# A change to a kernel

A Trainium2 kernel in raw Bass. Each change is traced through the code before it is run; then its result is given, and at the end why.

## The inputs

From the reference program:

~~~python
D_MODEL = 1024
BATCH = 1
SEQ = 1024
DEPTH = 2
N_EVEN = (DEPTH + 1) // 2
N_ODD = DEPTH // 2
LRU_WIDTH = 512
LRU_BLOCKS = 8
LRU_BLOCK = LRU_WIDTH // LRU_BLOCKS
LRU_CONV = 4
LRU_C = 8.0
MLA_HEADS = 8
Q_LORA = 256
KV_LORA = 128
QK_NOPE = 64
QK_ROPE = 32
V_HEAD = 64
ROPE_THETA = 10000.0
Q_BLOCK = 128
EVEN_IN = 2 * LRU_WIDTH + Q_LORA + KV_LORA + QK_ROPE
EVEN_MIX = LRU_WIDTH + MLA_HEADS * V_HEAD
M_HEADS = 4
M_QK = 128
M_V = 256
M_CHUNK = 64
GATE_CAP = 15.0
ODD_IN = 2 * M_HEADS * M_QK + 2 * M_HEADS * M_V + 2 * M_HEADS
ODD_MIX = M_HEADS * M_V
D_FF = 2816
FFN_CONV = 3
EPS = 1e-6
kernel_name = "hybrid_rglru_mla_mlstm_convffn"
~~~

The reference program's inputs, by name, type and shape:

~~~text
x: float32 [1, 1024, 1024]
positions: int32 [1, 1024]
e_norm_g: float32 [1, 1024]
e_w_in: float32 [1, 1024, 1440]
e_lru_conv_w: float32 [1, 4, 512]
e_lru_conv_b: float32 [1, 512]
e_lru_w_a: float32 [1, 8, 64, 64]
e_lru_b_a: float32 [1, 8, 64]
e_lru_w_x: float32 [1, 8, 64, 64]
e_lru_b_x: float32 [1, 8, 64]
e_lru_lambda: float32 [1, 512]
e_q_norm_g: float32 [1, 256]
e_w_qb: float32 [1, 256, 768]
e_kv_norm_g: float32 [1, 128]
e_w_kvb: float32 [1, 128, 1024]
e_w_out: float32 [1, 1024, 1024]
o_norm_g: float32 [1, 1024]
o_w_in: float32 [1, 1024, 3080]
o_b_igate: float32 [1, 4]
o_b_fgate: float32 [1, 4]
o_out_norm_g: float32 [1, 1024]
o_w_out: float32 [1, 1024, 1024]
f_norm_g: float32 [2, 1024]
f_w_up: float32 [2, 1024, 5632]
f_conv_w: float32 [2, 3, 5632]
f_conv_b: float32 [2, 5632]
f_w_down: float32 [2, 2816, 1024]
final_norm_g: float32 [1024]
~~~

## The kernel

This version passes the check below. Parts that the changes do not touch are left out, as marked.

~~~python
from contextlib import ExitStack
import numpy as np
import concourse.bass as bass
from concourse import mybir
ALU = mybir.AluOpType
ACT = mybir.ActivationFunctionType
F32 = mybir.dt.float32
F32R = mybir.dt.float32r
I32 = mybir.dt.int32
AX_X = mybir.AxisListType.X
P = 128
D = 1024
S = 1024
HALF = 512
KT = D // P
# ... lines 16 to 18 left out
LRU_T = LRU_W // P
# ... lines 20 to 29 left out
FT = D_FF // P
FG = FT // 2
RING = 4
STAGE = 2
# ... lines 34 to 41 left out
PLAIN = 8
# ... lines 43 to 56 left out
NPAR = _n
# ... lines 58 to 68 left out
        self.eng, self.sem, self.n, self.shift = eng, sem, 0, 0
    def link(self, ins):
        ins.then_inc(self.sem, 1)
        self.n += 1
        self.eng.wait_ge(self.sem, self.shift + self.n)
# ... lines 74 to 85 left out
def build(nc, wt, xt, pos, par, con, wqb, wkvb, wlru, wg, spill, out):
    with ExitStack() as ctx:
# ... lines 88 to 90 left out
        def sem(name):
            if name not in sems:
                sems[name] = ctx.enter_context(nc.semaphore(name))
            return sems[name]
# ... lines 95 to 110 left out
        pars = at("pars", c0, [P, NPAR])
# ... lines 112 to 114 left out
        cw = at("cw", c0, [P, 2, 8])
# ... lines 116 to 153 left out
        upg = at("upg", f1, [P, S + 2])
        upv = at("upv", f1 + 4 * KB + 32, [P, S + 2])
        cvg = at("cvg", f1 + 8 * KB + 64, [P, S])
        h1 = f1 + 12 * KB + 64
        hid_hi = at("hid_hi", h1, [P, 2, S], F32R)
        hid_lo = at("hid_lo", h1 + 8 * KB, [P, 2, S], F32R)
        cvv = at("cvv", h1 + 8 * KB, [P, 2, S])
# ... lines 161 to 228 left out
        ps = psum("ps", [P, 8, HALF])
        halves = [slice(s * HALF, (s + 1) * HALF) for s in range(2)]
        w_landed = [sem(f"w_landed{n}") for n in range(STAGE)]
        w_hi, w_ready, w_used = sem("w_hi"), sem("w_ready"), sem("w_used")
        x_in = [sem(f"x_in{k}") for k in range(KT)]
        x_second = [sem(f"x_second{k}") for k in range(KT)]
        half_done = sem("half_done")
        def block_hi(q):
            return whi[:, 2 + q % 4 // 2, q % 2 * HALF:(q % 2 + 1) * HALF]
        def block_lo(q):
            return wlo[:, 2 + q % 4 // 2, q % 2 * HALF:(q % 2 + 1) * HALF]
        stage_free = [sem(f"stage_free{n}") for n in range(STAGE)]
        block = ctx.enter_context(nc.Block())
        @block.sync
        def _(sp):
            sp.dma_start(pars[:], par).then_inc(sem("pars_in"), 16)
            def load(t, n, round_):
                if n is not None:
                    sp.wait_ge(w_ready, n)
                sp.dma_start(stage[:, round_, :], wt[bass.ds(t * P, P), :]).then_inc(w_landed[round_], 16)
# ... lines 249 to 260 left out
            def block_load(t, r, used):
                sp.wait_ge(stage_free[r], used)
                sp.dma_start(stage[:, r, :], wt[bass.ds(t * P, P), :]).then_inc(w_landed[r], 16)
            def mlp_loads(L, t0):
                u = 0 if L == "F0" else STAGE_USES
                sp.wait_ge(w_ready, t0 + PLAIN)
                sp.dma_start(stage[:, 0, :], wt[bass.ds((t0 + PLAIN) * P, P), :]).then_inc(w_landed[0], 16)
                sp.dma_start(stage[:, 1, :], wt[bass.ds((t0 + PLAIN + 1) * P, P), :]).then_inc(w_landed[1], 16)
# ... lines 269 to 292 left out
        def _(pool):
            def split(r, landed, hi_count, used):
                slot, st = r % RING, r % STAGE
                pool.wait_ge(w_landed[st], landed)
                if used is not None:
                    pool.wait_ge(w_used, used)
# ... lines 299 to 301 left out
            def rest(r, hi_count):
                slot, st = r % RING, r % STAGE
                pool.wait_ge(w_hi, hi_count)
                nc.gpsimd.tensor_tensor(wlo[:, slot, :], stage[:, st, :], whi[:, slot, :].bitcast(F32),
                                        ALU.subtract).then_inc(w_ready, 1)
# ... lines 307 to 313 left out
            def block_rest(L, q, c, src):
                pool.wait_ge(sem(L + "b_hi"), q + 1)
                nc.gpsimd.tensor_tensor(block_lo(c), src, block_hi(c).bitcast(F32), ALU.subtract
                                        ).then_inc(sem(L + "b_ready"), 1)
            def up_blocks(L, sg, sv, landed, i, q, c):
# ... lines 319 to 322 left out
                nc.gpsimd.tensor_tensor(s3_tmp[:, :], a11, a21, ALU.subtract).then_inc(sem(L + "b_sum"), 1)
# ... lines 324 to 326 left out
                pool.wait_ge(sem(L + "b_ready"), q + 1)
                nc.gpsimd.tensor_tensor(a11, a21, a11, ALU.subtract).then_inc(sem(L + "b_sum"), 1)
# ... lines 329 to 334 left out
                pool.wait_ge(sem(L + "b_ready"), q + 6)
                pool.sem_inc(stage_free[sv], 1)
                nc.gpsimd.tensor_tensor(a12, a12, a11, ALU.subtract).then_inc(sem(L + "b_sum"), 1)
                pool.wait_ge(sem(L + "b_sum"), i * 4 + 4)
                block_rest(L, q + 6, c + 6, a12)
                pool.wait_ge(sem(L + "b_ready"), q + 7)
                pool.sem_inc(stage_free[sg], 1)
            def down_blocks(L, s0, s1, landed, q, c):
# ... lines 343 to 347 left out
                pool.wait_ge(sem(L + "b_ready"), q + 3)
                pool.sem_inc(stage_free[s0], 1)
                block_rest(L, q + 3, c + 3, stage_half(s1, 1))
                pool.wait_ge(sem(L + "b_ready"), q + 4)
# ... lines 352 to 356 left out
            def mlp_blocks(L, t0):
                landed = (t0 + PLAIN) // STAGE * 16 + 16
                pool.wait_ge(w_used, t0 + 6)
# ... lines 360 to 367 left out
                pool.sem_inc(w_hi, 3 * FT - PLAIN)
                pool.sem_inc(w_ready, 3 * FT - PLAIN)
# ... lines 370 to 431 left out
        def act_squares(act, name, ready, std_at=None):
            for n, (k, s) in enumerate(units(name)):
                ready(k, s)
                act_square(act, name, k, s, hT[:, k, :], scratch(name)[0])
                if n == std_at:
                    act_std(act, name, 0)
# ... lines 438 to 442 left out
        def act_round(act, name, std_0=False):
            if std_0:
                act_std(act, name, 0)
            for n in range(2 * KT):
# ... lines 447 to 449 left out
                nc.scalar.copy(ahi[:, n % KT, halves[n // KT]], norm_piece(name, n)).then_inc(sem("norm_hi"), 1)
        def dve_accumulate(dve, name, k, s):
# ... lines 452 to 454 left out
            squares, sums, _ = scratch(name)
# ... lines 456 to 464 left out
        def dve_norm(dve, ch, name, gain):
            work = [(n % KT, halves[n // KT]) for n in range(2 * KT)]
            def lo(n):
                k, tok = work[n]
                dve.wait_ge(sem("norm_hi"), nbase(name, "piece") + n + 1)
                nc.vector.tensor_tensor(alo[:, k, tok], norm_piece(name, n), ahi[:, k, tok].bitcast(F32),
                                        ALU.subtract).then_inc(sem("norm_ready"), 1)
# ... lines 472 to 486 left out
        def product3(bank, wcols, slot, rhs_k, k_first, k_last, tok):
            hi, lo = whi[:, slot, wcols], wlo[:, slot, wcols]
# ... lines 489 to 491 left out
        def m_tile(pe, t, slot, banks, evac=None, xn=None):
            pe.wait_ge(w_ready, t + 1)
            for s in range(2):
# ... lines 495 to 502 left out
                mm.then_inc(half_done if s == 0 else w_used, 1)
        def normed_tiles(pe, t, name, count=2):
            pe.wait_ge(w_ready, t + count)
            for s in range(2):
                for k in range(KT):
# ... lines 508 to 510 left out
                    for n in range(count):
                        mm = product3(ps[:, 2 * n + s, :], slice(k * P, (k + 1) * P), slot_of(t + n),
                                      (ahi[:, k, :], alo[:, k, :]), k == 0, k == KT - 1, halves[s])
                        if k == KT - 1:
                            mm.then_inc(half_done if s == 0 else w_used, 1)
# ... lines 516 to 524 left out
            return {"B11": kept(0, 0), "B21": kept(4, 0), "B22": kept(4, 1), "T1": kept(0, 1),
                    "T2": stored(5, 3), "T3": stored(0, 1), "T4": stored(4, 2)}[name]
        def pe_mlp(pe, L, t0, next_norm):
            up_read, added = sem(L + "up_read"), sem(L + "added")
            b_ready, b_used, ev, uv = (sem(L + n) for n in ("b_ready", "b_used", "ev", "uv"))
            def up(t, n, gv):
                m_tile(pe, t, slot_of(t), (2 * gv, 2 * gv + 1),
# ... lines 532 to 537 stand in the diff
                    pe.wait_ge(added, n + 1)
                    for j in range(2):
                        mm = product3(ps[:, 4 + n % 4, :], slice(m * P, (m + 1) * P), slot_of(t + j),
                                      (hid_hi[:, j, :], hid_lo[:, j, :]), j == 0, j == 1, halves[s])
                    mm.then_inc(sem(L + "down") if n < 2 * KT - 1 else w_used, 1 if n < 2 * KT - 1 else 2)
            def product(q, c, bank, rhs, first):
                pe.wait_ge(b_ready, q + 1)
                for k, (hi, lo) in enumerate(operand(rhs)):
                    wk = slice(k * P, (k + 1) * P)
                    nc.tensor.matmul(ps[:, bank, :], block_hi(c)[:, wk], hi, start=first and k == 0, stop=False,
                                     skip_group_check=True)
                    nc.tensor.matmul(ps[:, bank, :], block_hi(c)[:, wk], lo, start=False, stop=False,
                                     skip_group_check=True)
                    mm = nc.tensor.matmul(ps[:, bank, :], block_lo(c)[:, wk], hi, start=False, stop=(k == 3),
                                          skip_group_check=True)
                mm.then_inc(b_used, 1)
            def up_blocks(i, q, c, which, first=False):
# ... lines 555 to 562 left out
                pe.wait_ge(uv, i * 5 + 4)
# ... lines 564 to 566 left out
                pe.wait_ge(uv, i * 5 + 5)
                product(q + 3, c + 3, 3, "T1", True)
                pe.wait_ge(ev, i * 2 + 3)
                product(q + 4, c + 4, 0, "B21", False)
                if first:
                    pe.wait_ge(sem("t_lo"), t_count(L, "t4", 3))
                pe.wait_ge(uv, i * 5 + 7)
# ... lines 574 to 603 stand in the diff
                up_blocks(i + 1, q + 7, c + 7, ("hid", g * 4 + 2))
                down(g, q + 14, c + 14)
            normed_tiles(pe, t0, L + "n")
            for n in (1, 2):
                for gv in range(2):
                    up(t0 + 2 * n + gv, n, gv)
            first_down(t0 + 6)
            pe.wait_ge(up_read, 12)
            pair(1, 0, 0, 0, first=True)
            with pe.Fori(0, (FG - 3) // 2) as r:
                for j in range(2):
# ... lines 615 to 621 stand in the diff
        def half_base(t):
            n = t
            for a, b in ((T_L1_V, T_L1_V + 8),):
                n -= max(0, min(t, b) - a)
            for f in (T_FFN0, T_FFN1):
                if t >= f + 3 * FT:
                    n -= 3 * FT - 6
            return n
        def act_mlp(act, ch, L, t0, layer):
            hb = half_base(t0)
            b_used, ev, b_sum, b_hi = (sem(L + n) for n in ("b_used", "ev", "b_sum", "b_hi"))
            col = _cols[f"conv{layer}"]
            def stage_half(r, n):
                return stage[:, r, n * HALF:(n + 1) * HALF]
# ... lines 636 to 665 stand in the diff
            def round_piece(k, n, dst):
                nc.scalar.copy(dst, pieces[place(k, n)][:, :]).then_inc(sem("t_hi"), 1)
            def t3_hi(k):
                act.wait_ge(sem("t_sum"), t_base(L) + 4 * k + 2)
                round_piece(k, 1, rpieces[place(k, 0)][:, :])
            def block(q, c, src, sums=None, landed=None):
                if sums is not None:
                    act.wait_ge(b_sum, sums)
                if landed is not None:
                    act.wait_ge(w_landed[landed[0]], landed[1])
                nc.scalar.copy(block_hi(c), src).then_inc(b_hi, 1)
            def up_block(sg, landed, i, q, c, n):
                sv = 1 - sg
                if n == 0:
                    block(q, c, stage_half(sg, 0), landed=(sg, landed))
                elif n == 1:
                    block(q + 1, c + 1, stage_half(sg, 0), sums=i * 4 + 3)
                elif n == 2:
                    block(q + 2, c + 2, s3_tmp[:, :], sums=i * 4 + 1)
                elif n == 3:
                    block(q + 3, c + 3, stage_half(sv, 0), sums=i * 4 + 2)
                elif n == 4:
                    block(q + 4, c + 4, stage_half(sg, 1))
                elif n == 5:
                    block(q + 5, c + 5, stage_half(sv, 1), landed=(sv, landed))
                else:
                    block(q + 6, c + 6, stage_half(sg, 1), sums=i * 4 + 4)
            def down_block(s0, landed, q, c, n):
                r = s0 if n % 2 == 0 else 1 - s0
                block(q + n, c + n, stage_half(r, n // 2), landed=(r, landed))
            def snapshot(i, f, q):
                act.wait_ge(b_used, q + 1)
                act.wait_ge(sem(L + "conv"), f * 4 - 2)
                nc.scalar.copy(upg[:, 2 + HALF:2 + S], ps[:, 0, :]).then_inc(ev, 1)
            def first_quarter(q):
                act.wait_ge(b_used, q + 5)
                nc.scalar.copy(upg[:, 2:2 + HALF], ps[:, 0, :]).then_inc(ev, 1)
            def next_blocks(q, next_block):
                for n in range(4):
                    if n == 1:
                        first_quarter(q)
                    else:
                        act.wait_ge(b_used, q + 4 + n)
                    next_block(n)
            def up1(g, landed, i, q, c):
# ... lines 711 to 715 left out
                act.wait_ge(b_used, q + 2)
                up_block(0, landed, i, q, c, 5)
                first_tap(f, 0, 1, 1, 1, ("uv", i * 5 + 6))
                act.wait_ge(b_used, q + 3)
                up_block(0, landed, i, q, c, 6)
                hidden_half(f, 0, 1, 1)
            def up2(g, landed, i, q, c):
# ... lines 723 to 725 left out
                act.wait_ge(b_used, q + 1)
                up_block(1, landed, i, q, c, 4)
                first_tap(f, 1, 0, 1, 7, ("conv", f * 4 + 1))
                silu_half(f, 0)
                snapshot(i, f + 1, q)
                first_tap(f, 1, 1, 0, 7, ("conv", f * 4 + 2))
                act.wait_ge(b_used, q + 2)
                up_block(1, landed, i, q, c, 5)
                silu_half(f, 1)
                first_tap(f, 1, 1, 1, 1, ("uv", i * 5 + 6))
                act.wait_ge(b_used, q + 3)
                up_block(1, landed, i, q, c, 6)
                hidden_half(f, 1, 0, 7)
                hidden_half(f, 1, 1, 1)
            def pair(g, landed, i, q, c):
                up1(g, landed, i, q, c)
                next_blocks(q, lambda n: up_block(1, landed + 16, i + 1, q + 7, c + 7, n))
                up2(g, landed + 16, i + 1, q + 7, c + 7)
                next_blocks(q + 7, lambda n: down_block(0, landed + 32, q + 14, c + 14, n))
                act.wait_ge(ev, i * 2 + 6)
                first_tap(g * 2 + 2, 0, 0, 0, 7, ("uv", i * 5 + 15))
                first_tap(g * 2 + 2, 0, 0, 1, 1, ("hid", g * 4 + 4))
                silu_half(g * 2 + 2, 0)
                silu_half(g * 2 + 2, 1)
                act.wait_ge(b_used, q + 16)
                up_block(0, landed + 48, i + 2, q + 18, c + 18, 0)
                up_block(0, landed + 48, i + 2, q + 18, c + 18, 1)
                act.wait_ge(b_used, q + 18)
# ... lines 754 to 784 stand in the diff
                for j in range(2):
                    pair(r * 2 + (j + 1), r * 96 + (landed + 48 * j), r * 4 + 2 * j, r * 36 + 18 * j, 18 * j)
            n = FG - 3
            pair(n + 1, landed + 48 * n, 2 * n, 18 * n, 18 * n)
            n = FG - 2
# ... lines 790 to 801 stand in the diff
            first_tap(f, 1, 1, 1, 1, ("hid", f * 2 + 1))
            hidden_half(f, 1, 1, 1)
# ... lines 804 to 837 stand in the diff
                src = upg if gv == 0 else upv
                acc_, a = ps[:, bank, :], s * HALF
                def w(i):
                    return pars[:, bass.ds(f * 8 + (col + gv * 4 + i), 1)]
                dve.wait_ge(sem(L + "tap"), tap)
                ch.link(nc.vector.scalar_tensor_tensor(out=acc_, in0=src[:, a + 1:a + 1 + HALF], scalar=w(1), in1=acc_,
                                                       op0=ALU.mult, op1=ALU.add))
                nc.vector.scalar_tensor_tensor(out=cvg[:, halves[s]] if gv == 0 else acc_,
                                               in0=src[:, a + 2:a + 2 + HALF], scalar=w(2), in1=acc_,
                                               op0=ALU.mult, op1=ALU.add).then_inc(sem(L + "conv"), 1)
            def half_prod(f, s, bank, conv=None):
                dve.wait_ge(sem(L + "silu"), f * 2 + (1 + s))
                dve.wait_ge(sem(L + "conv"), f * 4 + (3 + s if conv is None else conv))
                nc.vector.tensor_tensor(ps[:, bank, :], cvg[:, halves[s]], ps[:, bank, :], ALU.mult
                                        ).then_inc(sem(L + "prod"), 1)
            def half_lo(f, j, s, bank):
                dve.wait_ge(sem(L + "hid_hi"), f * 2 + (1 + s))
# ... lines 855 to 861 stand in the diff
                dve.wait_ge(sem("t_sum"), t_base(L) + 4 * k + 1)
                nc.vector.tensor_tensor(x12, x22, x12, ALU.subtract).then_inc(sem("t_sum"), 1)
                dve.wait_ge(sem("t_sum"), t_base(L) + 4 * k + 2)
                nc.vector.tensor_tensor(x22, x22, t1, ALU.subtract).then_inc(sem("t_sum"), 1)
                dve.wait_ge(sem("t_sum"), t_base(L) + 4 * k + 3)
                nc.vector.tensor_tensor(x21, x21, x22, ALU.subtract).then_inc(sem("t_sum"), 1)
            def piece_lo(name, k, n, hi, out=None):
                dve.wait_ge(sem("t_hi"), t_count(L, name, k))
                dve.wait_ge(sem("t_sum"), t_base(L) + 4 * k + 4)
                nc.vector.tensor_tensor(rpieces[place(k, n)][:, :] if out is None else out, pieces[place(k, n)][:, :],
                                        hi.bitcast(F32), ALU.subtract).then_inc(sem("t_lo"), 1)
            def t3_lo(k):
                piece_lo("t3", k, 1, rpieces[place(k, 0)][:, :])
# ... lines 875 to 880 left out
            g0, g1 = upg[:, 2:2 + HALF], upg[:, 2 + HALF:2 + S]
            v0, v1 = upv[:, 2:2 + HALF], upv[:, 2 + HALF:2 + S]
            def mix(i, q, n):
                if n == 0:
                    dve.wait_ge(b_used, q + 2)
                    dve.wait_ge(ev, i * 2 + 3)
                    out, a, bank = g1, g1, 1
                elif n == 1:
                    dve.wait_ge(b_used, q + 3)
                    out, a, bank = v1, g1, 2
                elif n == 2:
                    dve.wait_ge(b_used, q + 4)
                    out, a, bank = v1, v1, 3
                elif n == 3:
                    dve.wait_ge(b_used, q + 6)
                    out, a, bank = v0, g1, 2
                else:
                    dve.wait_ge(b_used, q + 7)
                    out, a, bank = g1, g1, 3
                if n >= 1:
                    dve.wait_ge(uv, i * 5 + (5 + n))
                nc.vector.tensor_tensor(out, a, ps[:, bank, :], ALU.add).then_inc(uv, 1)
            def add(g, n, done, last=False):
# ... lines 904 to 907 left out
                nc.vector.tensor_tensor(h, h, ps[:, bank, :], ALU.add).then_inc(sem(L + "added"), 1)
            def up1(g, i, q, last=False):
# ... lines 910 to 917 left out
                dve.wait_ge(sem(L + "conv"), f * 4 + 4)
# ... lines 919 to 922 left out
            def up2(g, i, q):
# ... lines 924 to 928 left out
                taps(f, 1, 1, 1, tap_count(f, 4))
                columns(f + 2, 1)
                dve.wait_ge(sem(L + "conv"), f * 4 + 4)
                mix(i, q, 1)
                half_prod(f, 0, 7)
                half_prod(f, 1, 1)
                mix(i, q, 2)
                half_lo(f, 1, 0, 7)
                half_lo(f, 1, 1, 1)
            def pair(g, i, q):
# ... lines 939 to 944 left out
                for n in range(2 * KT):
                    if n in (3, 6):
                        taps(g * 2 + 2, 0, n // 3 - 1, (7, 1)[n // 3 - 1], tap_count(g * 2 + 2, n // 3))
                    if n == KT - 1:
                        done = (b_used, q + 16)
                    elif n == 2 * KT - 1:
                        done = (b_used, q + 18)
                    else:
                        done = (sem(L + "down"), (g - 1) * (2 * KT - 2) + (2 * KT - 1 + (n + 1 if n < KT else n)))
                    add(g, n, done)
            dve.sem_inc(sem(L + "added"), 4)
# ... lines 956 to 986 stand in the diff
                    t2_lo(n)
                elif n == 4:
                    t3_lo(3)
                elif n < 9:
                    t1_lo(n - 5)
                elif n < 13:
                    t4_lo(n - 9)
            with dve.Fori(0, (FG - 3) // 2) as r:
# ... lines 995 to 997 left out
            ch.leave((FG - 3) // 2)
            n = FG - 3
            pair(n + 1, 2 * n, 18 * n)
            n, g = FG - 2, FG - 1
            i, q, f = 2 * n, 18 * n, 2 * FG - 1
            up1(g, i, q, last=True)
            taps(f, 0, 0, 7, tap_count(f, 1))
            mix(i, q, 3)
            taps(f, 1, 0, 1, tap_count(f, 2))
            half_prod(f, 0, 1, 2)
            mix(i, q, 4)
            half_lo(f, 1, 0, 1)
            taps(f, 0, 1, 7, tap_count(f, 3))
            taps(f, 1, 1, 1, tap_count(f, 4))
            half_prod(f, 1, 1)
            half_lo(f, 1, 1, 1)
            for n in range(2 * KT):
                m, s = n % KT, n // KT
                add(g, n, (sem(L + "down"), (g - 1) * (2 * KT - 2) + (2 * KT - 1 + n + 1)) if n < 2 * KT - 1
# ... lines 1017 to 1023 stand in the diff
                for b in range(4):
                    m_tile(pe, i * 4 + (t0 + b), (t0 + b) % RING, (2 * (b % 2), 2 * (b % 2) + 1),
                           lambda s: pe.wait_ge(read, i * 8 + (2 * b + s + 1)),
                           ready if b == 0 else None)
        out_order = [(0, 0), (1, 0), (2, 0), (0, 1), (1, 1), (2, 1)] + [(m, s) for m in range(3, KT) for s in range(2)]
        out_reuses = {3: 0, 4: 1, 5: 3, 6: 4, 7: 5}
        def out_bank(m):
            return 2 * m if m < 3 else 2 * ((m - 3) % 2)
        def dve_mixed_out(dve, ch, t0, x_count, next_norm):
            hb = half_base(t0)
            for m, s in out_order:
                dve.wait_ge(x_in[m], x_count)
                if s == 0:
                    dve.wait_ge(half_done, hb + m + 1)
                else:
                    dve.wait_ge(w_used, t0 + m + 1)
# ... lines 1040 to 1044 left out
                elif m >= 3:
                    dve_accumulate(dve, next_norm, m - 1, s)
            dve_diagonal(dve, ch, next_norm, 0, scratch(next_norm)[2])
        def dve_out(dve, ch, L, t0, x_count, next_norm):
            hb = half_base(t0)
            for m in range(KT):
                dve.wait_ge(x_in[m], x_count)
                for s in range(2):
                    if s == 0:
                        dve.wait_ge(half_done, hb + m + 1)
                    else:
                        dve.wait_ge(w_used, t0 + m + 1)
# ... lines 1057 to 1062 left out
        def _(pe):
            pe.sem_inc(sem("yt"), 1)
            pe.sem_inc(sem("o"), 2)
            def raw_tiles():
                lag = 8
                for n in range(2 * KT + lag):
                    if n < 2 * KT:
# ... lines 1070 to 1073 left out
                        for j in range(2):
                            mm = product3(ps[:, 2 * j + s, :], slice(k * P, (k + 1) * P), j,
                                          (ahi[:, k, :], alo[:, k, :]), k == 0, k == KT - 1, halves[s])
                            if k == KT - 1:
                                mm.then_inc(half_done if s == 0 else w_used, 1)
# ... lines 1079 to 1086 left out
                    if n >= lag:
# ... lines 1088 to 1092 left out
                        if k == KT - 1:
                            mm.then_inc(half_done if s == 0 else w_used, 1)
# ... lines 1095 to 1191 left out
            def turn(p, n, last):
# ... lines 1193 to 1195 left out
                if n == 0:
                    pe.wait_ge(sem("proj_read"), p * 8 + (8 if last else 12))
# ... lines 1198 to 1236 left out
            def gate_product():
                pe.wait_ge(sem("wg_split"), 1)
                for s in range(2):
                    for k in range(KT):
                        wk, tok = slice(k * P, (k + 1) * P), halves[s]
# ... lines 1242 to 1275 left out
            normed_tiles(pe, T_L1, "n1")
# ... lines 1277 to 1285 left out
            with pe.Fori(0, 2) as n:
                for j in range(4):
                    slot = slot_of(T_L1_V + j)
                    pe.wait_ge(w_ready, n * 4 + (T_L1_V + j + 1))
                    for c in range(TT):
# ... lines 1291 to 1302 left out
                        if c == TT - 1:
                            mm.then_inc(w_used, 1)
# ... lines 1305 to 1326 left out
            def out_gate(c, part):
# ... lines 1328 to 1336 left out
                if part % 4 == 3:
                    mm.then_inc(half_done if s == 0 else w_used, 1)
# ... lines 1339 to 1389 left out
            for n, (m, s) in enumerate(out_order):
# ... lines 1391 to 1403 left out
                mm.then_inc(half_done if s == 0 else w_used, 1)
# ... lines 1405 to 1412 left out
        def _(act):
# ... lines 1414 to 1422 left out
            def first_hi(r):
                act.wait_ge(w_landed[r % STAGE], 16 * (r // STAGE + 1))
                nc.scalar.copy(whi[:, r, :], stage[:, r % STAGE, :]).then_inc(w_hi, 1)
# ... lines 1426 to 1428 left out
            def spread_read(s):
                act.wait_ge(sem("norm_bc"), nbase("n0", "half") + s + 1)
                nc.scalar.copy(rbc[:, halves[s]], ps[:, norm_banks["n0"][s], :]).then_inc(sem("rbc_in"), 1)
# ... lines 1432 to 1447 left out
            def gate_weights(j):
                if j >= 2:
                    act.wait_ge(sem("lru_pre"), 4 * (j - 1))
                nc.scalar.copy(wlfix[:, j % 2, :], wlru_s[:, j, :]).then_inc(sem("wlfix_in"), 1)
# ... lines 1452 to 1494 left out
            def head_weights(h, par):
                if not isinstance(h, int) or h >= 2:
                    act.wait_ge(sem("proj"), h * 4 - 4)
                for n in range(2):
                    nc.scalar.copy(wh[:, par, n * P:(n + 1) * P],
                                   wqb_s[:, n, bass.ds(h * P, P)]).then_inc(sem("wh_in"), 1)
                nc.scalar.copy(wh[:, par, 2 * P:3 * P], wkvb_s[:, bass.ds(h * P, P)]).then_inc(sem("wh_in"), 1)
            head_weights(0, 0)
            head_weights(1, 1)
            act.wait_ge(w_used, T_L0_OUT)
            for j in range(LRU_T):
                act.wait_ge(sem("ylru"), j + 1)
                nc.scalar.copy(ahi[:, j, :], ylru[:, j, :]).then_inc(sem("lru_hi"), 1)
            for c in range(TT):
                act.wait_ge(sem("v_mm"), c + 1)
                nc.scalar.copy(vtok[:, c, :], ps[:, 0 + c % 2, :]).then_inc(sem("v_read"), 1)
            def nope(h, par, part, bank=0):
# ... lines 1512 to 1516 left out
                else:
                    nc.scalar.copy(kh[0:NOPE, par, tok], ps[0:NOPE, bank, :]).then_inc(sem("proj_read"), 1)
# ... lines 1519 to 1531 left out
            def y_hi(p, n):
# ... lines 1533 to 1535 left out
                nc.scalar.copy(hi.rearrange("p a b -> p (a b)"),
                               ps[:, 0, 0:blocks * P]).then_inc(sem("y_hi"), 1)
            def head_pair(p, last=False):
                for i in range(16):
                    par, k = i // 8, i % 8
                    if not (last and i == 15):
# ... lines 1542 to 1546 left out
                    if k < 4 and not (last and par == 1):
                        nope(p * 2 + par + 1, 1 - par, k)
                    if k == 4 and not last:
# ... lines 1550 to 1555 left out
            with act.Fori(0, HEADS // 2 - 1) as p:
                head_pair(p)
            head_pair(HEADS // 2 - 1, last=True)
            act.wait_ge(sem("o"), 8 * HEADS + 2)
            for k in range(KT):
                act.dma_start(hT[:, k, :], xt[k * P:(k + 1) * P, :]).then_inc(x_in[k], 16)
            act_squares(act, "F0n", lambda k, s: act.wait_ge(sem("L0res"), 2 * k + s + 5))
# ... lines 1563 to 1569 stand in the diff
            act.wait_ge(sem("wg_in"), 16)
            nc.scalar.copy(wghi[:], wgs[:]).then_inc(sem("wg_hi"), 1)
            hb = half_base(T_L1)
            def head_part(h, qk):
                for s in range(2):
                    if s == 0:
                        act.wait_ge(half_done, hb + 2 * h + qk + 1)
                    else:
                        act.wait_ge(w_used, T_L1 + 2 * h + qk + 1)
# ... lines 1579 to 1581 left out
                    else:
                        ins = nc.scalar.copy(kT[:, h, tok], ps[:, 2 + s, :])
# ... lines 1584 to 1587 left out
            nc.scalar.copy(grow, spread_banks(4)[0:8, :]).then_inc(sem("gates_act"), 1)
# ... lines 1589 to 1603 left out
            with act.Fori(0, 2) as n:
                for c in range(TT):
                    if c < TT - 1:
                        act.wait_ge(sem("v1_mm"), n * (TT - 1) + (c + 1))
                    else:
                        act.wait_ge(w_used, n * 4 + (T_L1_V + 4))
# ... lines 1610 to 1624 left out
            hb = half_base(T_L1_O)
# ... lines 1626 to 1629 left out
            def gate_done(m, s):
                if s == 0:
                    act.wait_ge(half_done, hb + m + 1)
                else:
                    act.wait_ge(w_used, T_L1_O + m + 1)
            def gate_raw(m, s):
                gate_done(m, s)
                nc.scalar.copy(gate_place(m, s), gate_bank(4)).then_inc(sem("o_raw"), 1)
# ... lines 1638 to 1676 left out
            for m in range(KT):
                gate_sigmoid(m, 1)
            for m in range(KT):
                mix_hi(m, 1)
            act.wait_ge(sem("L1mix"), 2 * KT)
            for k in range(KT):
                act.dma_start(hT[:, k, :], spill[:, k * S:(k + 1) * S]).then_inc(x_in[k], 16)
# ... lines 1684 to 1690 stand in the diff
            ch = Chain(dve, sem("dve_chain"))
            for name in ("y_read", "o_read"):
                dve.sem_inc(sem(name), 1)
            dve.sem_inc(sem("norm_xn"), 2 * KT)
            nc.vector.memset(eps, EPS).then_inc(sem("eps_set"), 1)
            dve.sem_inc(sem("L0res"), 4)
            nc.vector.memset(xrp[:, 0:3], 0.0).then_inc(sem("xr_head"), 1)
            dve.wait_ge(sem("pars_in"), 16)
            lam = pars[:, _cols["lru"]:_cols["lru"] + 8 * LRU_T].rearrange("p (j n) -> p j n", n=8)[:, :, 7]
# ... lines 1700 to 1716 left out
            def raw_lo(k, s):
                dve.wait_ge(sem("norm_hi"), s * KT + k + 1)
                nc.vector.scalar_tensor_tensor(out=alo[:, k, halves[s]], in0=hT[:, k, halves[s]],
                                               scalar=pcol("e_g", k), in1=ahi[:, k, halves[s]].bitcast(F32),
                                               op0=ALU.mult, op1=ALU.subtract).then_inc(sem("norm_ready"), 1)
# ... lines 1722 to 1748 left out
            def branch_in(j):
# ... lines 1750 to 1752 left out
                for s in range(2):
                    if s == 0:
                        dve.wait_ge(half_done, 2 * j + 1)
                    else:
                        dve.wait_ge(w_used, 2 * j + 1)
# ... lines 1758 to 1785 left out
            def gate_in(j):
                if j >= 1:
                    dve.wait_ge(sem("ylru"), j)
                dve.wait_ge(w_used, 2 * j + 2)
# ... lines 1790 to 1801 left out
            def latent(n, t, bank):
                dve.wait_ge(w_used, t + 1)
# ... lines 1804 to 1829 left out
            for j in range(LRU_T):
                dve.wait_ge(sem("lru_hi"), j + 1)
                nc.vector.tensor_tensor(alo[:, j, :], ylru[:, j, :], ahi[:, j, :].bitcast(F32),
                                        ALU.subtract).then_inc(sem("lru_split"), 1)
            dve.wait_ge(w_used, T_L0_OUT)
# ... lines 1835 to 1871 left out
            def y_lo(p, n):
# ... lines 1873 to 1876 left out
                lo = alo[:, bass.ds(p + LRU_T, 1), tok].rearrange("p a b -> p (a b)")
# ... lines 1878 to 1905 left out
            nc.vector.tensor_tensor(wglo[:], wgs[:], wghi[:].bitcast(F32), ALU.subtract).then_inc(sem("wg_split"), 1)
# ... lines 1907 to 1978 left out
            def mix_lo(m, s):
                dve.wait_ge(sem("L1hi"), s * KT + m + 1)
                nc.vector.tensor_tensor(alo[:, m, halves[s]].rearrange("p (c t) -> p c t", c=4), gated(m, s),
                                        ahi[:, m, halves[s]].bitcast(F32).rearrange("p (c t) -> p c t", c=4),
                                        ALU.subtract).then_inc(sem("L1mix"), 1)
# ... lines 1984 to 2046 left out
            for s in range(2):
                dve.wait_ge(sem("norm_bc"), nbase("nf", "half") + s + 1)
# ... lines 2049 to 2068 left out
def kernel(**inputs):
# ... lines 2070 to 2112 left out
    def columns(v):
        return v.reshape(-1, P).T
# ... lines 2115 to 2158 left out
~~~

## The check

Each version is built for the chip and then run in the instruction-level simulator with its race detector on. The run must end, and the outputs must be finite and agree with the reference within bounds. A version can fail by a data race, a semaphore race, a deadlock, NaN or inf, wrong values, a read of memory that it has not written, or a refusal by the build. The simulator fills memory that was never written with NaN and refuses most reads of bytes that still belong to an earlier tile. The race detector takes semaphore waits and drains, with what follows from them, as order. Queue order serves between TensorE's matmuls and transposes, except in the row-tile case below; on another engine it does not order a compute instruction's write after an earlier compute instruction's read, whatever the distance. It also counts as data races, when nothing orders them, two engines on one PSUM bank and 32-partition quadrant, reads included; two matmuls from different row tiles of one tiling mode into one bank and quadrant; and two Pool instructions in which different Q7 cores both read or both write the same 16 partitions, the cores being counted from each operand's start partition. A wait on an engine's compute instruction covers its earlier compute instructions. Most reads of SBUF or PSUM bytes last written under another tensor's name are refused, padding included.

## Change 1, to the kernel above

~~~diff
--- before.py
+++ after.py
@@ -532,6 +532,7 @@
                        lambda s: pe.wait_ge(up_read, n * 4 + 2 * gv + s - 3))
             def first_down(t):
                 pe.wait_ge(w_ready, t + 2)
+                pe.wait_ge(sem(L + "conv"), 10)
                 pe.wait_ge(sem(L + "hid"), 4)
                 for n in range(2 * KT):
                     m, s = n // 2, n % 2
@@ -574,30 +575,38 @@
                 product(q + 5, c + 5, 2, "T4", False)
                 pe.wait_ge(uv, i * 5 + 8)
                 product(q + 6, c + 6, 3, "B22", False)
-            def down(g, q, c, last=False):
-                if not last:
-                    pe.wait_ge(sem(L + "hid"), g * 4 + 4)
+            def down_part(g, q, c, n, m, s, j):
+                pe.wait_ge(b_ready, q + (2 if m < 4 else 4))
+                pe.wait_ge(added, g * 2 * KT + max(4, n + 2))
+                b = c + 2 * (m // 4) + j
+                wk, tok = slice(m % 4 * P, (m % 4 + 1) * P), halves[s]
+                bank = ps[:, 4 + n % 3, :]
+                nc.tensor.matmul(bank, block_hi(b)[:, wk], hid_hi[:, j, tok], start=(j == 0), stop=False)
+                nc.tensor.matmul(bank, block_hi(b)[:, wk], hid_lo[:, j, tok], start=False, stop=False)
+                return nc.tensor.matmul(bank, block_lo(b)[:, wk], hid_hi[:, j, tok], start=False, stop=(j == 1))
+            def down(g, q, c):
+                pe.wait_ge(sem(L + "hid"), g * 4 + 4)
                 for n in range(2 * KT):
-                    m, s = (n % KT, n // KT) if last else (n // 2, n % 2)
-                    if last and m == 0:
-                        pe.wait_ge(sem(L + "hid"), g * 4 + 3 + s)
-                    pe.wait_ge(b_ready, q + (2 if m < 4 else 4))
-                    pe.wait_ge(added, g * 2 * KT + max(4, n + 2))
                     for j in range(2):
-                        b = c + 2 * (m // 4) + j
-                        wk, tok = slice(m % 4 * P, (m % 4 + 1) * P), halves[s]
-                        bank = ps[:, 4 + n % 3, :]
-                        nc.tensor.matmul(bank, block_hi(b)[:, wk], hid_hi[:, j, tok], start=(j == 0), stop=False)
-                        nc.tensor.matmul(bank, block_hi(b)[:, wk], hid_lo[:, j, tok], start=False, stop=False)
-                        mm = nc.tensor.matmul(bank, block_lo(b)[:, wk], hid_hi[:, j, tok], start=False,
-                                              stop=(j == 1))
-                    if n == 2 * KT - 1:
-                        mm.then_inc(b_used, 4 if last else 2)
-                    elif n == KT - 1 and not last:
+                        mm = down_part(g, q, c, n, n // 2, n % 2, j)
+                    if n == 2 * KT - 1 or n == KT - 1:
                         mm.then_inc(b_used, 2)
                     else:
                         mm.then_inc(sem(L + "down"), 1)
-                    if last and n == KT + 4:
+            def last_down(g, q, c):
+                for n in range(3):
+                    down_part(g, q, c, n, n, 0, 0)
+                for n in range(2 * KT):
+                    m, s = n % KT, n // KT
+                    if m == 0:
+                        pe.wait_ge(sem(L + "hid"), g * 4 + 3 + s)
+                    for j in range(1 if n < 3 else 0, 2):
+                        mm = down_part(g, q, c, n, m, s, j)
+                    if n == 2 * KT - 1:
+                        mm.then_inc(b_used, 4)
+                    else:
+                        mm.then_inc(sem(L + "down"), 1)
+                    if n == KT + 4:
                         pe_sums(pe, next_norm, 0, sq)
             def pair(g, i, q, c, first=False):
                 up_blocks(i, q, c, ("conv", g * 8 + 2), first)
@@ -615,7 +624,8 @@
                     pair(r * 2 + (j + 2), r * 4 + (2 * j + 2), r * 36 + (18 * j + 18), 18 * j + 18)
             n = FG - 2
             up_blocks(2 * n, 18 * n, 18 * n, ("conv", (FG - 1) * 8 + 2))
-            down(FG - 1, 18 * n + 7, 18 * n + 7, last=True)
+            pe.wait_ge(sem(L + "hid"), (FG - 1) * 4 + 2)
+            last_down(FG - 1, 18 * n + 7, 18 * n + 7)
             pe.sem_inc(w_used, 3 * FT - PLAIN)
             pe_spread(pe, next_norm, 0, diag)
             pe_sums(pe, next_norm, 1, sq)
@@ -636,30 +646,29 @@
             def first_tap(f, par, gv, s, bank, count):
                 act.wait_ge(sem(L + count[0]), count[1])
                 src = (upg if gv == 0 else upv)[:, s * HALF:(s + 1) * HALF]
-                act.wait_ge(sem(L + "cw"), f - 1)
+                act.wait_ge(sem(L + "cw"), f + 1)
                 w, b = (cw[:, par, gv * 4 + n:gv * 4 + n + 1] for n in (0, 3))
                 nc.scalar.activation(ps[:, bank, :], src, ACT.Identity, bias=b, scale=w).then_inc(sem(L + "tap"), 1)
-            def evac(n):
-                for gv in range(2):
-                    buf = upg if gv == 0 else upv
-                    if n >= 1:
-                        act.wait_ge(sem(L + "conv"), n * 4 + 2 * gv - 2)
-                    for s in range(2):
-                        if s == 0:
-                            act.wait_ge(half_done, n * 2 + (hb + gv + 1))
-                        else:
-                            act.wait_ge(w_used, t0 + 2 * n + gv + 1)
-                        nc.scalar.copy(buf[:, 2 + s * HALF:2 + (s + 1) * HALF],
-                                       ps[:, 2 * gv + s, :]).then_inc(sem(L + "up_read"), 1)
-            def silu(f):
-                act.wait_ge(sem(L + "conv"), f * 4 + 2)
-                nc.scalar.activation(cvg[:, :], cvg[:, :], ACT.Silu).then_inc(sem(L + "silu"), 2)
+            def evac(n, gv):
+                buf = upg if gv == 0 else upv
+                if n >= 1:
+                    act.wait_ge(sem(L + "conv"), n * 4 + 2 * gv - 2)
+                for s in range(2):
+                    if s == 0:
+                        act.wait_ge(half_done, n * 2 + (hb + gv + 1))
+                    else:
+                        act.wait_ge(w_used, t0 + 2 * n + gv + 1)
+                    nc.scalar.copy(buf[:, 2 + s * HALF:2 + (s + 1) * HALF],
+                                   ps[:, 2 * gv + s, :]).then_inc(sem(L + "up_read"), 1)
+            def evac_taps(n, gv):
+                evac(n, gv)
+                if gv == 1 and n >= 1:
+                    act.wait_ge(sem(L + "hid"), n * 2)
+                for s in range(2):
+                    first_tap(n, n % 2, gv, s, 4 + 2 * gv + s, ("up_read", n * 4 + 2 * gv + s + 1))
             def silu_half(f, s, conv=None):
                 act.wait_ge(sem(L + "conv"), f * 4 + (1 + s if conv is None else conv))
                 nc.scalar.activation(cvg[:, halves[s]], cvg[:, halves[s]], ACT.Silu).then_inc(sem(L + "silu"), 1)
-            def hidden(f, j):
-                act.wait_ge(sem(L + "prod"), f * 2 + 2)
-                nc.scalar.copy(hid_hi[:, j, :], cvv[:, j, :]).then_inc(sem(L + "hid_hi"), 2)
             def hidden_half(f, j, s, bank):
                 act.wait_ge(sem(L + "prod"), f * 2 + (1 + s))
                 nc.scalar.copy(hid_hi[:, j, halves[s]], ps[:, bank, :]).then_inc(sem(L + "hid_hi"), 1)
@@ -754,31 +763,35 @@
                 up_block(0, landed + 48, i + 2, q + 18, c + 18, 2)
                 up_block(0, landed + 48, i + 2, q + 18, c + 18, 3)
             act.sem_inc(ev, 2)
-            evac(0)
-            silu(0)
-            hidden(0, 0)
-            for k in range(2):
-                t3_hi(k)
-            evac(1)
-            silu(1)
-            hidden(1, 1)
-            t3_hi(2)
-            evac(2)
+            landed = (t0 + PLAIN) // STAGE * 16 + 16
+            for f in range(2):
+                evac_taps(f, 0)
+                for s in range(2):
+                    silu_half(f, s)
+                evac_taps(f, 1)
+                for s in range(2):
+                    hidden_half(f, f, s, 6 + s)
+                for k in range(f, 2 * f + 1):
+                    t3_hi(k)
+            evac_taps(2, 0)
+            for s in range(2):
+                silu_half(2, s)
+            evac(2, 1)
             for k in range(4):
                 act.wait_ge(sem("t_sum"), t_base(L) + 4 * k + 3)
                 round_piece(k, 3, rpieces[place(k, 5)][:, :])
-            silu(2)
             t3_hi(3)
             for k in range(4):
                 act.wait_ge(sem("t_sum"), t_base(L) + 4 * k + 1)
                 round_piece(k, 4, ahi[:, k, halves[1]])
+            act.wait_ge(sem(L + "down"), 8)
+            up_block(0, landed, 0, 0, 0, 0)
             for k in range(4):
                 act.wait_ge(sem("t_lo"), t_count(L, "t1", k))
                 act.wait_ge(sem("t_sum"), t_base(L) + 4 * k + 4)
                 round_piece(k, 2, rpieces[place(k, 4)][:, :])
-            landed = (t0 + PLAIN) // STAGE * 16 + 16
             act.wait_ge(w_used, t0 + PLAIN)
-            for n in range(4):
+            for n in range(1, 4):
                 up_block(0, landed, 0, 0, 0, n)
             act.wait_ge(sem(L + "added"), 20)
             with act.Fori(0, (FG - 3) // 2) as r:
@@ -790,12 +803,18 @@
             i, q, f = 2 * n, 18 * n, 2 * FG - 1
             landed += 48 * n
             up1(FG - 1, landed, i, q, q)
-            next_blocks(q, lambda n: down_block(1, landed + 16, q + 7, q + 7, n) if n < 2 else None)
+            act.wait_ge(b_used, q + 4)
+            down_block(1, landed + 16, q + 7, q + 7, 0)
+            first_quarter(q)
+            act.wait_ge(sem(L + "hid"), f * 2 - 1)
             first_tap(f, 1, 0, 0, 7, ("ev", i * 2 + 4))
+            down_block(1, landed + 16, q + 7, q + 7, 1)
+            silu_half(f, 0)
+            act.wait_ge(b_used, q + 6)
             down_block(1, landed + 16, q + 7, q + 7, 2)
+            first_tap(f, 1, 1, 0, 1, ("uv", i * 5 + 9))
+            act.wait_ge(b_used, q + 7)
             down_block(1, landed + 16, q + 7, q + 7, 3)
-            silu_half(f, 0)
-            first_tap(f, 1, 1, 0, 1, ("uv", i * 5 + 9))
             hidden_half(f, 1, 0, 1)
             first_tap(f, 1, 0, 1, 7, ("uv", i * 5 + 10))
             silu_half(f, 1, 3)
@@ -804,34 +823,6 @@
         def dve_mlp(dve, ch, L, t0, layer, next_norm):
             col = _cols[f"conv{layer}"]
             b_used, ev, uv = (sem(L + n) for n in ("b_used", "ev", "uv"))
-            def conv_step(f, gv, i):
-                def w(i):
-                    return pars[:, bass.ds(f * 8 + (col + gv * 4 + i), 1)]
-                a, b = 0, S
-                dst = cvg[:, :] if gv == 0 else cvv[:, f % 2, :]
-                src = upg if gv == 0 else upv
-                if i == 0:
-                    ch.link(nc.vector.tensor_scalar(dst, src[:, a:b], w(0), w(3), ALU.mult, ALU.add))
-                elif i == 1:
-                    ch.link(nc.vector.scalar_tensor_tensor(out=dst, in0=src[:, a + i:b + i], scalar=w(i),
-                                                           in1=dst, op0=ALU.mult, op1=ALU.add))
-                else:
-                    nc.vector.scalar_tensor_tensor(out=dst, in0=src[:, a + 2:b + 2], scalar=w(2), in1=dst,
-                                                   op0=ALU.mult, op1=ALU.add).then_inc(sem(L + "conv"), 2)
-            def gate_conv(f):
-                for i in range(3):
-                    conv_step(f, 0, i)
-            def value_conv(f, j):
-                for i in range(3):
-                    conv_step(f, 1, i)
-            def prod(f, j):
-                dve.wait_ge(sem(L + "silu"), f * 2 + 2)
-                dve.wait_ge(sem(L + "conv"), f * 4 + 4)
-                nc.vector.tensor_tensor(cvv[:, j, :], cvg[:, :], cvv[:, j, :], ALU.mult).then_inc(sem(L + "prod"), 2)
-            def lo(f, j):
-                dve.wait_ge(sem(L + "hid_hi"), f * 2 + 2)
-                nc.vector.tensor_tensor(hid_lo[:, j, :], cvv[:, j, :], hid_hi[:, j, :].bitcast(F32),
-                                        ALU.subtract).then_inc(sem(L + "hid"), 2)
             def columns(f, par):
                 nc.vector.tensor_copy(cw[:, par, :], pars[:, bass.ds(f * 8 + col, 8)]).then_inc(sem(L + "cw"), 1)
             def taps(f, gv, s, bank, tap):
@@ -855,7 +846,7 @@
                 nc.vector.tensor_tensor(hid_lo[:, j, halves[s]], ps[:, bank, :], hid_hi[:, j, halves[s]].bitcast(F32),
                                         ALU.subtract).then_inc(sem(L + "hid"), 1)
             def tap_count(f, n):
-                return f * 4 + (n - 10)
+                return f * 4 + n
             def sums(k):
                 x11, x12, x21, x22, t1 = (pieces[place(k, n)][:, :] for n in range(5))
                 nc.vector.tensor_tensor(t1, x12, x11, ALU.subtract).then_inc(sem("t_sum"), 1)
@@ -956,31 +947,28 @@
             dve.sem_inc(uv, 5)
             nc.vector.memset(upg[:, 0:2], 0.0)
             ch.link(nc.vector.memset(upv[:, 0:2], 0.0))
-            dve.wait_ge(sem(L + "up_read"), 2)
-            gate_conv(0)
-            dve.wait_ge(sem(L + "up_read"), 4)
-            value_conv(0, 0)
-            for k in range(2):
-                sums(k)
-            prod(0, 0)
-            lo(0, 0)
-            for k in range(2):
-                t3_lo(k)
-            dve.wait_ge(sem(L + "up_read"), 6)
-            gate_conv(1)
-            dve.wait_ge(sem(L + "up_read"), 8)
-            value_conv(1, 1)
-            sums(2)
-            prod(1, 1)
-            lo(1, 1)
+            for n in range(2):
+                columns(n, n)
+            for f in range(2):
+                for s in range(2):
+                    taps(f, 0, s, 4 + s, tap_count(f, 1 + s))
+                if f == 1:
+                    sums(1)
+                for s in range(2):
+                    taps(f, 1, s, 6 + s, tap_count(f, 3 + s))
+                columns(f + 2, f)
+                for s in range(2):
+                    half_prod(f, s, 6 + s)
+                sums(2 * f)
+                for s in range(2):
+                    half_lo(f, f, s, 6 + s)
+                t3_lo(f)
+            for s in range(2):
+                taps(2, 0, s, 4 + s, tap_count(2, 1 + s))
             t3_lo(2)
-            dve.wait_ge(sem(L + "up_read"), 10)
-            gate_conv(2)
             dve.wait_ge(sem(L + "up_read"), 12)
             dve.wait_ge(w_used, t0 + 6)
             sums(3)
-            for n in range(2):
-                columns(2 + n, n)
             for n in range(2 * KT):
                 add(0, n, (sem(L + "down"), n + 1) if n < 2 * KT - 1 else (w_used, t0 + PLAIN))
                 if n < 4:
@@ -1017,7 +1005,7 @@
                     else (b_used, BLOCKS), last=True)
                 if m >= 2:
                     dve_accumulate(dve, next_norm, m - 1, s)
-                if n == KT + 6:
+                if n == KT + 5:
                     dve_diagonal(dve, ch, next_norm, 0, diag)
         def m_tiles(pe, t0, count, read, ready):
             with pe.Fori(0, count // 4) as i:
@@ -1563,7 +1551,7 @@
             act_round(act, "F0n", std_0=True)
             act_mlp(act, ch, "F0", T_FFN0, 0)
             last_added = 2 * KT * (FG - 1) + 4
-            act_squares(act, "n1", lambda k, s: act.wait_ge(sem("F0added"), last_added + KT * s + k + 1), KT + 5)
+            act_squares(act, "n1", lambda k, s: act.wait_ge(sem("F0added"), last_added + KT * s + k + 1), KT + 3)
             act.dma_start(spill, hT[:, :, :].rearrange("p a b -> p (a b)")).then_inc(sem("spilled"), 16)
             act.dma_start(wgs[:], wg).then_inc(sem("wg_in"), 16)
             act_round(act, "n1")
@@ -1684,7 +1672,7 @@
             act_squares(act, "F1n", lambda k, s: act.wait_ge(sem("L1res"), out_order.index((k, s)) + 5))
             act_round(act, "F1n", std_0=True)
             act_mlp(act, ch, "F1", T_FFN1, 1)
-            act_squares(act, "nf", lambda k, s: act.wait_ge(sem("F1added"), last_added + KT * s + k + 1), KT + 5)
+            act_squares(act, "nf", lambda k, s: act.wait_ge(sem("F1added"), last_added + KT * s + k + 1), KT + 3)
             act_std(act, "nf", 1)
         @block.vector
         def _(dve):
~~~

### Trace

1. Hunks in order.
- PE `first_down`: adds a wait on conv 10.
- PE `down` is split into `down_part`, `down` and `last_down`. The last group issues the j=0 products of n=0..2 early, in banks 4..6, after hid (FG-1)*4+2.
- ACT: the `cw` wait moves from f-1 to f+1. The first taps in `evac_taps` and the halved hidden use banks 4..7.
- ACT prologue: reordered, with `up_block(...,0)` after down 8.
- ACT tail: `first_tap(f,1,0,0,7)` moves earlier behind hid f*2-1, and the down blocks are interleaved.
- DVE: the SBUF `cvv` convolution is removed, `tap_count` becomes f*4+n, the prologue uses `taps`/`half_prod`/`half_lo`, and `columns` moves.
- Norm: `dve_diagonal` moves from n=14 to 13, and the `act_squares` std from unit 13 to 11.

2. Counts.
- tap: the prologue issues 4+4+2=10 first taps, since f=2 has only its gate. The first pair's value tap is f=2, n=3. It was 8+3-10=1 and is now 11=10+1. Consistent.
- conv: f=0 gives 4, f=1 gives 4 and the f=2 gate gives 2, total 10 as before. silu is 6, and prod, hid_hi and hid are 4 each, as before.
- cw: four copies precede the pairs instead of two, and the wait rises by two.

3. First taps of f=0. Does ACT read unset columns 0:2 of `upg`? The memsets precede `columns(0,0)` on DVE and ACT waits cw 1, which covers them. The copies carry up_read 1 and 2; tap s=0 reads columns 0..511 after 1, and s=1 reads 512..1023 after 2. The value side waits 3 and 4. Covered.

4. Banks 4..7 at entry. Could the norm still use them? `evac(0,0)` waits half_done and then w_used t0+1 before either tap. PE gives w_used after all s=1 pieces of the normalised input, so the norm's spread values have been consumed. The exact norm banks are left out, but the wait follows their use.

5. Reuse of `upg`, `upv` and banks 4..7 for f=1.
- `evac(1,0)` waits conv 2: both f=0 gate taps have finished with `upg` and banks 4,5. They in turn waited for ACT's taps, so ACT's own earlier reads of `upg` are ordered.
- `evac(1,1)` waits conv 4.
- Banks 6,7 wait hid 2, so both `half_lo(0,...)` reads are over.
- f=2: conv 6 for the gate, conv 8 for the value buffer. No gap.

6. `cvg`. DVE `taps(1,0,0)` overwrites what `half_prod(0,...)` read on DVE, where queue order is not enough. It waits tap 5, and ACT issues that tap after `hidden_half(0,...)`, which waited prod 1 and 2. That closes f=1; f=2 closes likewise through prod 3 and 4. In `half_prod`, silu and conv 3+s order both inputs. It has one PSUM tensor and one SBUF tensor, legal for VectorE by the Trainium skill's PSUM page, and the words are fp32.

7. `cw` slots. `columns(2,0)` overwrites slot 0 after `taps(0,1,1)` waited tap 4, the last ACT read of it. `columns(3,1)` follows tap 8. The f=2 gate waits cw 3. Sound.

8. Hidden values. `hid_hi` is written by ACT and `hid_lo` by DVE under its own name, all halves for j=0,1, before hid 4. The removed alias `cvv` leaves no reader in the printed code. PE `first_down` uses banks 4+n%4: conv 10 frees 4 and 5, hid 4 frees 6 and 7.

9. `sums` order. DVE runs 0, then 1, 2, then 3. ACT `t3_hi` runs k=0, then 1 and 2, then 3 later, so t_hi keeps its order. `t3_lo(0)`, `(1)`, `(2)` wait for these in turn. Could they cross? ACT's `t3_hi(0)` needs t_sum 2 from `sums(0)`, which stands before `half_lo(0)`, and hidden halves precede it on ACT. At f=1, `sums(2)` again precedes `half_lo`, and `t3_lo(1)` needs only `t3_hi(1)`. No cycle.

10. Early `up_block` 0. It writes `whi[:,2,0:512]`, possibly being read by `first_down`. That half serves m=0..3, meaning n=0..7, and down 8 means n=7 is complete. The low half by Pool waits b_hi 1, so it inherits the same order. Blocks 1..3 still wait w_used t0+8. Deadlock? PE n=7 needs added 8, which is four initial plus adds 0..3. DVE's t2 work there was rounded before ACT's new wait. t4 is first needed at DVE n=9, after down 8 is possible. Closed.

11. Tail blocks on ACT, i=18.
- Block q+7 replaces q+3 after b_used q+4.
- Block q+8 replaces q+4 after `first_quarter`'s b_used q+5.
- Blocks q+9 and q+10 follow b_used q+6 and q+7. All four ring places have their wait.
- Bank 7: hid 41 is f=20 half 0, so its `half_lo` has left bank 7. DVE `up1` is partly left out, but that `half_lo` must lie before the printed `taps(f,0,0,7,...)`, and the work shown needs no later down block.
- Bank 1 waits uv i*5+9, from mix 3, after `up1` on DVE.
- `silu_half` waits conv 85, which DVE's first tail tap gives. The tap order gate 0, value 0, gate 1, value 1 matches 85..88.

12. `last_down`, g=10. hid 42 covers both halves of f=20, so `hid_hi[:,0]` and `hid_lo[:,0]` are ready. added 164 means the prior ten groups have been added, so banks 4,5,6 are free. The three j=0 parts start separate banks. Could a start clear another's bits? The Trainium skill's PSUM page gives clearing per bank, so no. j=1 follows after hid 43. At n=3 bank 4 needs added 165, the first add. Increments are 15 down and 4 b_used, as before. b_ready q+2 needs down block 1, whose ACT waits (b_used q+5, hid 41) do not depend on `last_down`. No cycle.

13. Norm timing. ACT unit 11 needs add 11, whose down 12 precedes PE's sums at n=12. PE n=12 needs ten adds. Then `act_std` proceeds. DVE n=12 accumulates unit 11 and n=13 accumulates unit 12, which ACT squares after the std. The diagonal follows at 13. PE n=13 needs only 11 adds. No circular wait; scratch addresses are left out, and the printed lines show no clash.

14. Weighing. Every relocated access has a covering count. The riskiest are ACT's early write to `whi` slot 2, closed by `act.wait_ge(sem(L + "down"), 8)`, and the early bank 7 tap, closed by hid f*2-1. The remaining doubt is the omitted scratch and `up1` lines. The forecast is a pass.

Verdict before the run: it passes the check (chance of passing: 84 in 100).

### Result

The version passed the check. It also gave the right result on a Trainium2 chip.

## Why change 1 passed

A near version deadlocked:

~~~text
DeadlockException: Deadlock detected!
simulate(): machine quiescent with 49 timeline(s) still parked — deadlock:
  core 0 I-10151: parked on SemWait { wait: SyncWait { sync_type: semaphore, id: 238, ant_name: Some("t_sum"), wait_mode: sem_ge_imm, wait_value: Some(6), wait_reg: None }, receive_overhead_ns: 8 }
  core 0 I-13404: parked on SemWait { wait: SyncWait { sync_type: semaphore, id: 234, ant_name: Some("F0tap"), wait_mode: sem_ge_imm, wait_value: Some(5), wait_reg: None }, receive_overhead_ns: 7 }
[cut]
~~~

From that version to this one:

~~~diff
--- before.py
+++ after.py
@@ -772,5 +772,5 @@
                 for s in range(2):
                     hidden_half(f, f, s, 6 + s)
-                for k in range(2 * f, f + 2):
+                for k in range(f, 2 * f + 1):
                     t3_hi(k)
             evac_taps(2, 0)
@@ -954,6 +954,5 @@
                     taps(f, 0, s, 4 + s, tap_count(f, 1 + s))
                 if f == 1:
-                    sums(2)
-                    t3_lo(1)
+                    sums(1)
                 for s in range(2):
                     taps(f, 1, s, 6 + s, tap_count(f, 3 + s))
@@ -961,12 +960,11 @@
                 for s in range(2):
                     half_prod(f, s, 6 + s)
-                sums(f)
+                sums(2 * f)
                 for s in range(2):
                     half_lo(f, f, s, 6 + s)
-                if f == 0:
-                    t3_lo(0)
-            t3_lo(2)
+                t3_lo(f)
             for s in range(2):
                 taps(2, 0, s, 4 + s, tap_count(2, 1 + s))
+            t3_lo(2)
             dve.wait_ge(sem(L + "up_read"), 12)
             dve.wait_ge(w_used, t0 + 6)
~~~

The easiest break was the `t_sum`/`tap` handshake between ACT and DVE in the prologue.

In the near version, ACT's trip f=0 ran `t3_hi(0)` and `t3_hi(1)`. The second waits for `t_sum` 4*1+2 = 6 (base 0, as the message's value fits). DVE had run only `sums(0)`, which gives 4, and then stood in `taps(1, 0, 0, ...)` at tap 5. ACT issues that tap in `evac_taps(1, 0)`, behind `t3_hi(1)`. `sums(1)` came only after f=1's `half_prod`. The message shows both ends: `t_sum` wait 6 and `F0tap` wait 5.

Here `for k in range(f, 2 * f + 1)` leaves only `t3_hi(0)` in trip 0, needing `t_sum` 2. In trip 1 ACT waits for 6 and 10 after its hidden halves. `sums(1)` follows the gate taps and `sums(2 * f)` follows `half_prod`, giving 8 and 12 without any later ACT work. `t3_lo(f)` now stands after `half_lo`. The near version's `t3_lo(1)` stood before f=1's `half_prod`, while the moved `t3_hi(1)` comes after `hidden_half(1, ...)`. Keeping it there would likely close another cycle (not run).

The deciding rule, in-order blocking waits with no producer left, comes from the code and the message.

The trace in hindsight. Step 9 decided it: it places `sums(0)` before trip 0's `t3_hi(0)` and `sums(2)` before `half_lo` in trip 1, and finds no cycle.

One phrase there is false: "`t3_lo(1)` needs only `t3_hi(1)`". `piece_lo` also waits for `t_sum` at `t_base(L) + 4 * k + 4`, offset 8 for k=1. `sums(1)` on DVE supplies it earlier, so the conclusion stands.

Step 4 rested on the left-out norm banks, step 11 on `up1`'s left-out lines, and step 13 on the scratch addresses. The simulator pass settles these doubts for the checker. The chip run shows a right result there, though it does not prove the absence of every race.

To carry over. When side work with its own semaphore is interleaved into two engines' in-order streams, list both streams trip by trip and check that each wait's producer stands before the other engine's next wait on work behind it.
